# A change to a kernel

A Trainium2 kernel in raw Bass. Each change is traced through the code before it is run; then its result is given, and at the end why.

## The inputs

From the reference program:

~~~python
D_MODEL = 1024
BATCH = 1
SEQ = 1024
DEPTH = 2
DEC_BATCH = 8
DEC_SEQ = 8
PAST_LEN = 2048
PAGE_SIZE = 128
N_A_LAYERS = DEPTH // 2
N_B_LAYERS = DEPTH - N_A_LAYERS
A_HEADS = 8
A_DQK = D_MODEL // 16
A_DV = D_MODEL // A_HEADS
A_CHUNK = 64
A_F_BIAS_LO = 3.0
A_F_BIAS_HI = 6.0
B_HEADS = 8
B_D_NOPE = 128
B_D_ROPE = 64
B_D_V = 128
B_KV_RANK = D_MODEL // 4
B_Q_RANK = D_MODEL // 2
Q_BLOCK = 128
ROPE_THETA = 10000.0
ATTN_SCALE = (B_D_NOPE + B_D_ROPE) ** -0.5
N_EXPERTS = 16
N_GROUPS = 4
EXPERTS_PER_GROUP = N_EXPERTS // N_GROUPS
TOP_K = 2
D_EXPERT = D_MODEL // 2
MOE_BLOCK = 128
ALPHA = (2 * DEPTH) ** 0.25
BETA = (8 * DEPTH) ** -0.25
EPS = 1e-6
kernel_name = 'yoco_mlstm_mla_grouped_moe_decoder_step'
f32 = jnp.float32
~~~

The reference program's inputs, by name, type and shape:

~~~text
x_prompt: float32 [1, 1024, 1024]
x_sample: float32 [8, 8, 1024]
cache_latent: float32 [160, 128, 256]
cache_krope: float32 [160, 128, 64]
page_table: int32 [8, 16]
state_C: float32 [1, 8, 8, 64, 128]
state_n: float32 [1, 8, 8, 64]
state_m: float32 [1, 8, 8]
c_prompt: float32 [1, 1024]
c_sample: float32 [8, 1024]
ada_w: float32 [2, 1024, 6144]
ada_b: float32 [2, 6144]
ln_g: float32 [2, 2, 1024]
ln_b: float32 [2, 2, 1024]
a_w_in: float32 [1, 1024, 3088]
a_b_gates: float32 [1, 16]
a_norm_g: float32 [1, 1024]
a_w_out: float32 [1, 1024, 1024]
b_w_kv_a: float32 [1024, 320]
b_kv_norm_g: float32 [256]
b_w_uk: float32 [256, 8, 128]
b_w_uv: float32 [256, 8, 128]
b_w_dq: float32 [1, 1024, 512]
b_q_norm_g: float32 [1, 512]
b_w_uq: float32 [1, 512, 1536]
b_w_o: float32 [1, 1024, 1024]
router_w: float32 [1024, 16]
router_b: float32 [16]
e_w_gate: float32 [2, 16, 1024, 512]
e_w_up: float32 [2, 16, 1024, 512]
e_w_down: float32 [2, 16, 512, 1024]
~~~

## The kernel

This version passes the check below. Parts that the changes do not touch are left out, as marked.

~~~python
from contextlib import ExitStack
import math
import numpy as np
import concourse.bass as bass
from concourse import mybir
F32 = mybir.dt.float32
F32R = mybir.dt.float32r
I32 = mybir.dt.int32
ALU = mybir.AluOpType
ACT = mybir.ActivationFunctionType
AX = mybir.AxisListType.X
P = 128
D = 1024
KD = D // P
HALF = 512
SEQ = 1024
BATCHES, STEPS = 8, 8
NSAMP = BATCHES * STEPS
N = SEQ + NSAMP
PT = SEQ // P
TILES = PT + 1
# ... lines 22 to 33 left out
KVW = 2 * PAGE + PAGE + KVR
E, GROUPS, PER = 16, 4, 4
# ... lines 36 to 42 stand in the diff
SCALE = float(NOPE + ROPE) ** -0.5
NEG = -1.0e30
# ... lines 45 to 47 left out
def rows_of(t):
    return NSAMP if t is TILES - 1 else P
def load_mods(eng, g, dst, layer, which, sample, sem):
    at = (layer * 6 + which) * D
    if not sample:
        eng.dma_start(dst[:, :], g.mods[0:1, at:at + D].broadcast_to([P, D])).then_inc(sem, 16)
# ... lines 54 to 57 left out
def keep_warm(T, g, dst, n):
    for _ in range(n):
        T.matmul(dst, g.ident[:], g.ident[:], start=True, stop=True, skip_group_check=True)
def stage_front(nc, g):
    CHUNKS = A_IN // HALF
    PIECE = 4 * HALF
    RING = 3
    with nc.cleanup_on_exit(), ExitStack() as ctx:
        def sb(n, s, d=F32):
            return ctx.enter_context(nc.sbuf_tensor(f"in_{n}", s, d))
        def sem(n):
            return nc.alloc_semaphore(f"in_{n}")
# ... lines 70 to 91 left out
        psG = ctx.enter_context(nc.psum_tensor("in_psG", [P, 2, HALF], F32))
        psA = ctx.enter_context(nc.psum_tensor("in_psA", [P, HALF], F32))
        s_gw, s_gh, s_T, s_xT, s_h, s_hh, s_hl, s_hi, s_lo, s_mm, s_ev, s_gm, s_ge, s_gt, s_gc = (sem(x) for x in (
# ... lines 95 to 97 left out
        s_x = [sem(f"x_loaded{j}") for j in range(5)]
# ... lines 99 to 101 left out
        s_st = [sem("stored_even"), sem("stored_odd"), sem("stored_sample")]
# ... lines 103 to 114 left out
        at = [g.x_at + 6 * D * 4, mods_at]
# ... lines 116 to 156 left out
        def _(sp):
# ... lines 158 to 186 left out
            def spread(dst, src):
# ... lines 188 to 196 left out
            for c in range(CHUNKS):
                for t in range(TILES):
                    n, slot = rows_of(t), t % 2 if t < PT else 2
# ... lines 200 to 726 left out
def stage_mlstm(nc, g):
    ORDER = (0, PT) + tuple(range(1, PT))
    LAST = len(ORDER) - 1
    S = ORDER.index(PT)
    with nc.cleanup_on_exit(), ExitStack() as ctx:
        def sb(n, s, d=F32):
            return ctx.enter_context(nc.sbuf_tensor(f"m_{n}", s, d))
        def sem(n):
            return nc.alloc_semaphore(f"m_{n}")
# ... lines 736 to 770 left out
        psY = ctx.enter_context(nc.psum_tensor("m_psY", [P, 4, P], F32))
# ... lines 772 to 779 left out
        s_cs, s_st, s_dec = sem("state_loaded"), sem("states_stored"), sem("state_decayed")
        s_rows, s_mean, s_ss, s_dev = (sem(x) for x in ("norm_rows_loaded", "out_mean", "out_squares", "out_deviation"))
        s_kz, s_kwz = sem("batch_keys_zeroed"), sem("keys_by_batch")
        s_w = [sem(f"out_w_loaded{k}") for k in range(KD)]
        s_ng, s_side, s_hi, s_lo, s_mh, s_ml, s_out = (sem(x) for x in (
            "out_norm_loaded", "out_side_loaded", "out_w_upper", "out_w_lower", "mix_upper", "mix_lower", "tile_projected"))
# ... lines 786 to 1231 left out
        def _(v):
# ... lines 1233 to 1248 left out
            def weigh(i):
                s = i % 2
                v.wait_ge(s_sel, i + 1)
                v.wait_ge(s_S, i + 1)
                for b in range(2):
                    V.tensor_tensor(ex[:, s, b:H:2, :], ex[:, s, b:H:2, :],
                                    psT[:, b, :].rearrange("p (h s) -> p h s", h=4), ALU.mult)
                v.drain()
                v.sem_inc(s_P, 1)
# ... lines 1258 to 1355 left out
def stage_out_proj(nc, g, layer, weight, x_prompt, x_sample):
    with nc.cleanup_on_exit(), ExitStack() as ctx:
        def sb(n, s, d=F32):
            return ctx.enter_context(nc.sbuf_tensor(f"o{layer}_{n}", s, d))
        def sem(n):
            return nc.alloc_semaphore(f"o{layer}_{n}")
# ... lines 1362 to 1371 left out
        scale, shift = sb("scale", [P, D]), sb("shift", [P, D])
# ... lines 1373 to 1381 left out
        s_eps, s_ss = sem("eps_ready"), sem("squares_summed")
# ... lines 1383 to 1393 left out
        READ = 1 if EARLY else 0
# ... lines 1395 to 1398 left out
        s_hi, s_lo, s_ld, s_gate, s_rw, s_mh, s_ml, s_Y, s_read, s_mean, s_sd, s_h2, s_T, s_hT, s_R, s_done = (
# ... lines 1400 to 1404 left out
        s_sample, s_fill = sem("sample_mods_loaded"), sem("rows_filled")
        s_st = [sem("h2_stored0"), sem("h2_stored1")]
# ... lines 1407 to 1411 left out
        def _(sp):
# ... lines 1413 to 1431 left out
            sp.dma_start(rw[:, :, 0:E], g.router_w.rearrange("(k p) e -> p k e", p=P)).then_inc(s_rw, 16)
# ... lines 1433 to 1438 left out
            for which, dst in ((GATE1, gateS), (SCALE2, scaleS), (SHIFT2, shiftS)):
                load_mods(sp, g, dst, layer, which, True, s_sample)
            for t in range(TILES):
# ... lines 1442 to 1455 stand in the diff
            def project(t, ks):
# ... lines 1457 to 1523 left out
        def _(act):
# ... lines 1525 to 1530 left out
            def deviation(t):
# ... lines 1532 to 1683 left out
def stage_experts(nc, g, layer):
    with nc.cleanup_on_exit(), ExitStack() as ctx:
        def sb(n, s, d=F32):
            return ctx.enter_context(nc.sbuf_tensor(f"e{layer}_{n}", s, d))
        def sem(n):
            return nc.alloc_semaphore(f"e{layer}_{n}")
# ... lines 1690 to 1699 left out
        raw = [raw_gate_up[:, 0, :], raw_gate_up[:, 1, :], raw_down[:]]
# ... lines 1701 to 1707 stand in the diff
        psG = ctx.enter_context(nc.psum_tensor(f"e{layer}_psG", [P, 2, FE], F32))
        psH = ctx.enter_context(nc.psum_tensor(f"e{layer}_psH", [P, FT, P], F32))
        psY = ctx.enter_context(nc.psum_tensor(f"e{layer}_psY", [P, 2, HALF], F32))
# ... lines 1711 to 1714 left out
        s_tok, s_ask, s_x, s_xt, s_xh, s_xl, s_xu = (sem(n) for n in (
            "tokens_ready", "rows_asked", "rows_gathered", "rows_turned", "xT_upper", "xT_lower", "xT_half_used"))
        s_silu, s_hid, s_ht, s_hh, s_hl, s_out, s_st, s_end = (sem(n) for n in (
            "silu_ready", "hidden_ready", "hidden_turned", "hT_upper", "hT_lower", "y_out", "y_stored", "passed"))
        s_ld, s_e, s_oh, s_cnt, s_num, s_tab = (sem(x) for x in (
# ... lines 1720 to 1725 stand in the diff
        def scratch(n, shape, d=F32):
            t = nc.alloc_sbuf_tensor_at(f"e{layer}_{n}", shape, d, offset=at[0])
            at[0] += -(-math.prod(shape[1:]) * 4 // 32) * 32
            return t
        sh3 = [P, TILES, E]
        rb, counts = scratch("bias", [P, E]), scratch("counts", [P, P + TILES])
# ... lines 1732 to 1737 left out
        both, place = scratch("both", [P, TILES + 1, E], F32R), scratch("place", sh3)
        before, every = scratch("before", [P, P], F32R), scratch("every", [P, P], F32R)
        more, least = scratch("more", [P, E, TILES]), scratch("least", [P, E, TILES])
        upto, summed = scratch("upto", [P, E, E]), scratch("summed", [P, E, E])
# ... lines 1742 to 1754 stand in the diff
                                     partf[:, 1, k * TILES + lo:k * TILES + hi].unsqueeze(2).broadcast_to(shape),
                                     ALU.is_equal)
        def slots(eng, body):
            used = table(eng, g.slots_used, 0)
            with eng.Fori(0, SLOTS - 1) as b:
                with eng.If(used > b + 1):
                    body(b)
                with eng.Else():
                    eng.sem_inc(s_end, 1)
        @block.sync
        def _(sp):
# ... lines 1766 to 1768 left out
            def load(z, b):
                with sp.If(table(sp, g.slot_fresh, b) > 0):
                    e = table(sp, g.slot_expert, b) + layer * E
                    sp.wait_ge(s_lo[z], b * PIECES + PIECES)
                    fetch(z, e)
                with sp.Else():
                    sp.wait_ge(s_raw[z], b * 16)
                    sp.sem_inc(s_raw[z], 16)
                sp.drain()
# ... lines 1778 to 1785 left out
            def slot(b):
                load(DOWN, b + 1)
                load(UP, b + 2)
                load(GATE, b + 3)
# ... lines 1790 to 1803 left out
        def _(po):
# ... lines 1805 to 1821 stand in the diff
            def turn_x(b):
                pe.wait_ge(s_x, 16 * b + 16)
# ... lines 1824 to 1851 left out
            def turn_hidden(b):
                pe.wait_ge(s_hid, b + 2)
                for f in range(FT):
                    mm = T.transpose(psH[:, f, :], hid[:, f * P:(f + 1) * P], g.ident[:])
# ... lines 1856 to 1862 stand in the diff
                        mm = piece(psY[:, y2, :], hh, hl, DOWN, c, 1,
                                   lambda k: slice(k * D + y2 * HALF, k * D + (y2 + 1) * HALF))
                mm.then_inc(s_used[DOWN], 1)
            def slot(b):
                pe.wait_ge(s_xl, b * 2 + 2)
                turn_x(b + 1)
                up(b)
                pe.wait_ge(s_silu, b + 1)
                gate(b + 1, 0)
                turn_hidden(b)
                gate(b + 1, 1)
                down(b)
# ... lines 1875 to 1884 left out
            keep_warm(T, g, psG[:, 1, 0:P], 26)
            pe.wait_ge(s_slot, 1)
# ... lines 1887 to 1898 stand in the diff
            slots(pe, slot)
            last = table(pe, g.slots_used, 0) - 1
# ... lines 1901 to 1904 left out
        def _(act):
# ... lines 1906 to 1910 left out
            def renew(z, b, fresh, used, pieces=range(PIECES)):
                with act.If(fresh > 0):
                    act.wait_ge(s_used[z], used)
# ... lines 1914 to 1919 left out
            def silu(b):
                act.wait_ge(s_used[GATE], b + 1)
                S.activation(hid[:], psG[:, 0, :], ACT.Silu).then_inc(s_silu, 1)
            def copy_hidden(b):
                act.wait_ge(s_ht, b + 1)
# ... lines 1925 to 1936 stand in the diff
                if not first:
                    store(b - 1)
                act.wait_ge(s_xt, b + 2)
                act.wait_ge(s_xu, b + 1)
                copy_x(0)
                renew(DOWN, b, now, b + 1, range(2))
                act.wait_ge(s_used[UP], b + 1)
                copy_x(1)
                renew(DOWN, b, now, b + 1, range(2, PIECES))
                copy_hidden(b)
# ... lines 1947 to 1954 stand in the diff
            S.copy(before[:], g.tri[:, 2, :])
# ... lines 1956 to 1962 left out
            copy_x(1)
# ... lines 1964 to 1987 stand in the diff
            V = nc.vector
# ... lines 1989 to 2012 left out
            def slot(b):
                now, soon = (table(v, g.slot_fresh, b + j) for j in range(2))
                renew(GATE, b + 1, soon)
                lower_x(b + 1, 0)
                renew(DOWN, b, now, range(1))
                multiply(b)
                lower_x(b + 1, 1)
                renew(DOWN, b, now, range(1, 3))
                lower_hidden(b)
                renew(DOWN, b, now, range(3, PIECES))
                renew(UP, b + 1, soon)
# ... lines 2024 to 2084 left out
            def weigh():
                V.tensor_tensor(ws[:], g.weight[:, 0, :], g.weight[:, 1, :], ALU.add)
                v.drain()
                V.reciprocal(ws[:], ws[:])
# ... lines 2089 to 2094 stand in the diff
                total = psY[:, 0, TILES * E:(TILES + 1) * E]
                V.tensor_tensor(more[:], total.unsqueeze(2).broadcast_to([P, E, TILES]), least[:], ALU.is_gt)
# ... lines 2097 to 2113 left out
                places = desti[:].rearrange("p k t -> p (k t)")
# ... lines 2115 to 2120 left out
                ids = counts[:, P:P + TILES].unsqueeze(2).broadcast_to([P, TILES, SLOTS])
                V.tensor_tensor(hot_slot[:].rearrange("p k t s -> p (k t) s"),
                                counts[:, 0:SLOTS].unsqueeze(1).broadcast_to(by_slot),
# ... lines 2124 to 2130 stand in the diff
                hot_rows(V, 1, 0, 5).then_inc(s_row, 1)
                hot_rows(V, 1, 5, TILES).then_inc(s_row, 1)
            def tables():
                V.tensor_scalar(slotf[:], slotf[:], float(E - 1), None, ALU.min)
# ... lines 2135 to 2141 stand in the diff
                v.drain()
# ... lines 2143 to 2150 left out
            tables_of_counts()
# ... lines 2152 to 2157 stand in the diff
                            g.count_up[:].unsqueeze(2).broadcast_to([P, TABLE, E]), ALU.is_le)
# ... lines 2159 to 2162 left out
            lower(GATE, 0, range(3))
# ... lines 2164 to 2171 stand in the diff
            v.sem_inc(s_split, 1)
            last = table(v, g.slots_used, 0) - 1
            renew(DOWN, last, table(v, g.slot_fresh, last))
            multiply(last)
            lower_hidden(last)
def stage_combine(nc, g, layer, last):
    with nc.cleanup_on_exit(), ExitStack() as ctx:
        def sb(n, s, d=F32):
# ... lines 2180 to 2210 stand in the diff
            if last:
                for t in range(PT):
                    sp.wait_ge(s_x, t + 1)
                    sp.dma_start(g.y_prompt[t * P:(t + 1) * P, :], g.x[:, t, :]).then_inc(s_st, 16)
                sp.wait_ge(s_x, TILES)
                sp.dma_start(g.y_sample, g.x[0:NSAMP, PT, :]).then_inc(s_st, 16)
# ... lines 2217 to 2233 stand in the diff
            pe.wait_ge(s_low, 1)
            for t in range(PT):
                par = t % 2
                pe.wait_ge(s_diag, t + 1)
                pe.wait_ge(s_cen, t + 1)
                if t >= 2:
                    pe.wait_ge(s_x, t - 1)
                for a in range(2):
                    cols = slice(a * HALF, (a + 1) * HALF)
                    T.matmul(psN[:, par, cols], ones[:], both_rows[:, cols], start=True, stop=False)
                    T.matmul(psN[:, par, cols], diag[:, par, :], g.x[:, t, cols], start=False, stop=True).then_inc(s_mm, 1)
# ... lines 2245 to 2256 stand in the diff
                    act.wait_ge(s_mm, 2 * t + a + 1)
                    S.copy(g.x[:, t, cols], psN[:, t % 2, cols])
                act.drain()
                act.sem_inc(s_x, 1)
            S.activation(junk[:, 0:1], g.ones[:, 0:1], ACT.Sqrt)
# ... lines 2262 to 2269 stand in the diff
                S.activation(junk[0:n, :], zr[0:n, t % RING, :], ACT.Square, bias=nmean[0:n, par:par + 1],
                             accum_out=ssq[0:n, par:par + 1])
                act.drain()
                act.sem_inc(s_ss, 1)
# ... lines 2274 to 2281 stand in the diff
                if t >= 1:
                    out(t - 1)
        @block.vector
        def _(v):
            V = nc.vector
            V.memset(lb33[:], 0.0)
# ... lines 2288 to 2306 stand in the diff
                v.drain()
                V.scalar_tensor_tensor(out=z, in0=g.x[0:n, t, :], scalar=ALPHA, in1=z, op0=ALU.mult, op1=ALU.add,
# ... lines 2309 to 2312 left out
                v.sem_inc(s_mean, 1)
            def centred(t):
                n, par = rows_of(t), t % 2
                V.scalar_tensor_tensor(out=g.x[0:n, t, :], in0=zr[0:n, t % RING, :], scalar=nmean[0:n, par:par + 1],
                                       in1=lg[0:n, :], op0=ALU.add, op1=ALU.mult).then_inc(s_cen, 1)
            def reciprocal(t):
                n, par = rows_of(t), t % 2
                d = sd[0:n, par:par + 1]
                v.wait_ge(s_dev, t + 1)
                V.reciprocal(d, d).then_inc(s_rec, 1)
# ... lines 2323 to 2331 stand in the diff
                    gated(t + 1)
                if t == 0:
# ... lines 2334 to 2341 stand in the diff
            V.scalar_tensor_tensor(out=g.x[0:n, PT, :], in0=g.x[0:n, PT, :], scalar=sd[0:n, par:par + 1], in1=lbS[:],
                                   op0=ALU.mult, op1=ALU.add)
            v.drain()
            v.wait_ge(s_x, PT)
            v.sem_inc(s_x, 1)
def stage_combine_latents(nc, g):
# ... lines 2348 to 2350 left out
    with nc.cleanup_on_exit(), ExitStack() as ctx:
        def sb(n, s, d=F32):
            return ctx.enter_context(nc.sbuf_tensor(f"l_{n}", s, d))
        def sem(n):
            return nc.alloc_semaphore(f"l_{n}")
# ... lines 2356 to 2371 left out
        scale, shift = sb("scale", [P, D]), sb("shift", [P, D])
# ... lines 2373 to 2388 left out
        s_vT, s_vec, s_up, s_low, s_braw, s_bup, s_blow = (sem(x) for x in (
# ... lines 2390 to 2408 stand in the diff
            load_mods(sp, g, gateS, 0, GATE2, True, s_gateS)
            load_mods(sp, g, scale, 1, SCALE1, True, s_mods)
            sp.dma_start(lg[0:NSAMP, :], g.ln_g[1:2, :].broadcast_to([NSAMP, D])).then_inc(s_ln, 16)
            sp.dma_start(lb[0:NSAMP, :], g.ln_b[1:2, :].broadcast_to([NSAMP, D])).then_inc(s_ln, 16)
            def keep(i):
                t, n = i, rows_of(i)
                sp.wait_ge(s_zn, i + 1)
                sp.dma_start(g.x_kept[t * P:t * P + n, :], g.x[0:n, t, :]).then_inc(s_kept[i % 2], 16)
            def store(i):
                t, n, par = i, rows_of(i), i % 2
                sp.wait_ge(s_nrm, i + 1)
                sp.dma_start(g.lat[t * P:t * P + n, :], lat[0:n, par, :]).then_inc(s_st[par], 16)
                sp.dma_start(g.krope[t * P:t * P + n, :], kr[0:n, par, 0, :]).then_inc(s_st[par], 16)
            for i in range(TILES):
# ... lines 2423 to 2431 left out
                if i >= 2:
                    sp.wait_ge(s_T, 2 * (i - 1))
                    sp.wait_ge(s_kept[i % 2], 16 * (i // 2))
                    sp.dma_start(g.x[:, i - 2, :], g.w_uq[i - 2:i - 1].rearrange("o p n -> (o p) n")
                                 ).then_inc(g.s_first[i - 2], 16)
            store(LAST)
            keep(LAST)
            sp.wait_ge(s_st[0], 32 * (PT // 2 + 1))
            sp.wait_ge(s_st[1], 32 * (PT // 2))
            sp.wait_ge(s_kept[0], 16 * (PT // 2 + 1))
# ... lines 2442 to 2459 stand in the diff
            pe.wait_ge(g.s_l_rows, 64)
# ... lines 2461 to 2467 left out
            def turn(i, z):
                t, n = i, rows_of(i)
                pe.wait_ge(s_zn, i + 1)
# ... lines 2471 to 2533 left out
            mm.then_inc(s_mm, 1)
# ... lines 2535 to 2537 left out
        def _(act):
# ... lines 2539 to 2541 left out
            def upper(k):
                act.wait_ge(s_vec, 1)
                act.wait_ge(g.s_l_raw, 32)
                S.activation(whk[:, k, :], raw[:, k, 0:KVA], ACT.Copy, scale=feat[:, 0, k:k + 1])
# ... lines 2546 to 2556 stand in the diff
                S.activation(sd[0:n, par:par + 1], sd[0:n, par:par + 1], ACT.Sqrt).then_inc(s_dev, 1)
            def normalise_x(i):
                t, n, par = i, rows_of(i), i % 2
                act.wait_ge(s_off, i + 1)
                z = g.x[0:n, t, :]
                S.activation(z, z, ACT.Identity, bias=off[0:n, par:par + 1], scale=sd[0:n, par:par + 1]
                             ).then_inc(s_zn, 1)
# ... lines 2564 to 2579 left out
            def back(i):
# ... lines 2581 to 2587 left out
                act.drain()
# ... lines 2589 to 2598 stand in the diff
            normalise_x(0)
            copy_turned(0, 0)
# ... lines 2601 to 2607 stand in the diff
            act.drain()
            act.sem_inc(s_bup, 1)
            deviation(1)
            normalise_x(1)
            for i in range(TILES):
                if i == PT:
                    act.wait_ge(s_hT, 1)
# ... lines 2615 to 2622 stand in the diff
                    back(i - 1)
                if i + 2 < TILES:
                    deviation(i + 2)
# ... lines 2626 to 2632 left out
        def _(v):
# ... lines 2634 to 2649 left out
            def lower(k):
# ... lines 2651 to 2656 left out
                v.drain()
# ... lines 2658 to 2668 stand in the diff
                    v.wait_ge(g.s_l_gate, 16)
                V.tensor_tensor(z, z, (gateS if t == PT else gate)[0:n, :], ALU.mult).then_inc(s_gated, 1)
                v.drain()
# ... lines 2672 to 2678 stand in the diff
                    V.bn_stats(stats[0:n, a, :], z[:, a * HALF:(a + 1) * HALF])
# ... lines 2680 to 2682 left out
                V.tensor_scalar(sd[0:n, par:par + 1], mv[0:n, par, 1:2], EPS, None, ALU.add).then_inc(s_var, 1)
            def offset(i):
                n, par = rows_of(i), i % 2
                d = sd[0:n, par:par + 1]
                v.wait_ge(s_dev, i + 1)
# ... lines 2688 to 2782 left out
def stage_attend(nc, g):
# ... lines 2784 to 2787 left out
    with nc.cleanup_on_exit(), ExitStack() as ctx:
        def sb(n, s, d=F32):
            return ctx.enter_context(nc.sbuf_tensor(f"a_{n}", s, d))
        def sem(n):
            return nc.alloc_semaphore(f"a_{n}")
# ... lines 2793 to 3144 left out
        def _(act):
# ... lines 3146 to 3182 left out
            def head(pair, par2, more=True):
                h = pair * 2 + par2
                kind = list(tiles(par2))
                def exp(t, i, c):
                    par, (at, parts) = t % 2, banks(par2, t)
                    act.wait_ge(s_max, h * TILE_COUNT + t + 1)
                    if i is None:
                        if c >= 1:
                            S.activation(alpha[:, c % 2:c % 2 + 1], dS[:], ACT.Exp)
                        S.activation(pb[:, par, 0:HALF], psS[:, at, :], ACT.Exp, bias=nm[:, par:par + 1],
                                     scale=SCALE, accum_out=rsum[:, par:par + 1])
# ... lines 3194 to 3461 left out
def constants():
# ... lines 3463 to 3484 left out
    o["trig_feat"] = np.concatenate([cos, cos, -sin, sin], 1)[SEQ:].T
# ... lines 3486 to 3491 stand in the diff
CONST_SHAPES = {k: (v.shape, v.dtype) for k, v in constants().items()}
RESIDENT = ("ident", "tri", "lmask", "qmask", "smask", "zmask", "count_down", "count_up", "steps")
def build(nc, ins, const, outs, stages=99):
    g = Shared()
    g.x_prompt = ins["x_prompt"]
# ... lines 3497 to 3533 left out
    g.const = const
    ctx = ExitStack()
    with ctx:
        def dram(n, s, d=F32):
            return nc.dram_tensor(n, s, d, kind="Internal").ap()
        def sb(n, s, d=F32):
            return ctx.enter_context(nc.sbuf_tensor(n, s, d))
        g.mods = dram("mods", [9, 12 * D])
        g.qkvo = dram("qkvo", [N, A_IN])
# ... lines 3543 to 3549 stand in the diff
        g.x = sb("x", [P, TILES, D])
# ... lines 3551 to 3562 left out
        g.count_up = g.resident["count_up"]
# ... lines 3564 to 3570 stand in the diff
        with ExitStack() as gated:
            def gsb(n, s):
                return gated.enter_context(nc.sbuf_tensor(n, s, F32))
# ... lines 3574 to 3588 left out
            with nc.sbuf_tensor("mixT0", [P, KD, N], F32) as g.mixT, nc.psum_tensor("o0_ps", [P, 2, D], F32) as g.o_ps:
# ... lines 3590 to 3609 left out
        with nc.sbuf_tensor("mixT1", [P, KD, N], F32) as g.mixT:
            with ExitStack() as attending:
                def asb(n, s):
                    return attending.enter_context(nc.sbuf_tensor(n, s, F32))
# ... lines 3614 to 3617 left out
                g.s_first = [attending.enter_context(nc.semaphore(f"first_weights{h}")) for h in range(H)]
# ... lines 3619 to 3631 left out
def kernel(**inputs):
# ... lines 3633 to 3638 left out
    table = constants()
    const = {k: nc.dram_tensor(f"const_{k}", v.shape, mybir.dt.from_np(v.dtype), kind="ExternalInput").ap()
# ... lines 3641 to 3657 left out
~~~

## The check

Each version is built for the chip and then run in the instruction-level simulator with its race detector on. The run must end, and the outputs must be finite and agree with the reference within bounds. A version can fail by a data race, a semaphore race, a deadlock, NaN or inf, wrong values, a read of memory that it has not written, or a refusal by the build. The simulator fills memory that was never written with NaN and refuses most reads of bytes that still belong to an earlier tile. The race detector takes semaphore waits and drains, with what follows from them, as order. Queue order serves between TensorE's matmuls and transposes, except in the row-tile case below; on another engine it does not order a compute instruction's write after an earlier compute instruction's read, whatever the distance. It also counts as data races, when nothing orders them, two engines on one PSUM bank and 32-partition quadrant, reads included; two matmuls from different row tiles of one tiling mode into one bank and quadrant; and two Pool instructions in which different Q7 cores both read or both write the same 16 partitions, the cores being counted from each operand's start partition. A wait on an engine's compute instruction covers its earlier compute instructions. Most reads of SBUF or PSUM bytes last written under another tensor's name are refused, padding included.

## Change 1, to the kernel above

~~~diff
--- before.py
+++ after.py
@@ -36,7 +36,6 @@
 FE = 512
 FT = FE // P
 SLOTS = (2 * N + E * (P - 1)) // P
-FULL = 2 * N // P
 TABLE = SLOTS + 3
 ALPHA = 4.0 ** 0.25
 EPS = 1e-6
@@ -1442,14 +1441,13 @@
                 n = rows_of(t)
                 sp.wait_ge(s_h2, t + 1)
                 sp.dma_start(g.h2[t * P:t * P + n, :], h2[0:n, t % 2, :]).then_inc(s_st[t % 2], 16)
-                first = FULL + 2 * t
-                if layer == 0 and first < SLOTS:
-                    more = min(2, SLOTS - first) * P
-                    sp.dma_start(g.yrows[first * P:first * P + more, :], g.x_prompt[0:more, :]).then_inc(s_fill, 16)
+                if layer == 0:
+                    for j in range(2):
+                        sp.dma_start(g.ysum[j][t * P:(t + 1) * P, :], g.const["zeros"]).then_inc(s_fill, 16)
             sp.wait_ge(s_st[0], 16 * (PT // 2 + 1))
             sp.wait_ge(s_st[1], 16 * (PT // 2))
             if layer == 0:
-                sp.wait_ge(s_fill, 16 * -(-(SLOTS - FULL) // 2))
+                sp.wait_ge(s_fill, 16 * 2 * TILES)
         @block.tensor
         def _(pe):
             T = nc.tensor
@@ -1701,7 +1699,8 @@
         wh = sb("wh", [P, 3, UNIT], F32R)
         routing_at = nc.sbuf_base + UNIT * 4
         wl = sb("wl", [P, 3, UNIT], F32R)
-        tokens, tok = sb("tokens", [P, SLOTS], I32), sb("tok", [P, 1], I32)
+        tokens, tok = sb("tokens", [P, SLOTS], I32), sb("tok", [P, 2], I32)
+        row_weight, places = sb("row_weight", [P, SLOTS]), sb("places", [P, SLOTS], I32)
         xg = sb("xg", [P, D])
         y = sb("y", [P, D])
         psX = ctx.enter_context(nc.psum_tensor(f"e{layer}_psX", [P, KD, P], F32))
@@ -1720,6 +1719,8 @@
             "side_loaded", "exp_ready", "choices", "counted", "tokens_summed", "tables_ready"))
         s_low_tri, s_slot, s_row = (sem(x) for x in ("triangle_ready", "slots_ready", "rows_ready"))
         s_split = sem("weights_all_split")
+        s_norm, s_hw, s_wsum, s_rw, s_added, s_last = (sem(x) for x in (
+            "weights_of_choices", "marks_weighted", "row_weights_summed", "row_weights_ready", "rows_added", "last_rows_added"))
         block = ctx.enter_context(nc.Block())
         GATE, UP, DOWN = range(3)
         at = [routing_at]
@@ -1742,13 +1743,15 @@
         blocks, ends, tmp = scratch("blocks", [P, E]), scratch("ends", [P, E]), scratch("start", [P, E])
         destf, desti = scratch("dest_float", [P, 2, TILES]), scratch("dest_whole", [P, 2, TILES], I32)
         parti, partf = scratch("part_whole", [P, 2, 2 * TILES], I32), scratch("part_float", [P, 2, 2 * TILES])
-        hot_slot, hot_row = scratch("hot_slot", [P, 2, TILES, SLOTS], F32R), scratch("hot_row", [P, 2, TILES, P], F32R)
+        hot_slot, hot_row = scratch("hot_slot", [P, 2, TILES, SLOTS]), scratch("hot_row", [P, 2, TILES, P], F32R)
+        hot_id, hot_weight = scratch("hot_id", [P, 2, TILES, SLOTS], F32R), scratch("hot_weight", [P, 2, TILES, SLOTS])
+        row_at, spread = scratch("row_at", [P, 1]), scratch("spread", [P, SLOTS])
         full = scratch("full", [P, TABLE, E])
         slotf, fresh, taken = (scratch(n, [P, TABLE]) for n in ("slot_float", "fresh", "taken"))
         assert at[0] <= routing_at + 2 * UNIT * 4
         def table(eng, t, at):
             most = E - 1 if t is g.slot_expert else SLOTS
-            return eng.value_load(t[0:1, bass.ds(at, 1)], min_val=1 if t is g.slots_used else 0, max_val=most)
+            return eng.value_load(t[0:1, bass.ds(at, 1)], min_val=2 * N // P if t is g.slots_used else 0, max_val=most)
         def hot_rows(v, k, lo, hi):
             shape = [P, hi - lo, P]
             return v.tensor_tensor(hot_row[:, k, lo:hi, :], counts[:, 0:P].unsqueeze(1).broadcast_to(shape),
@@ -1805,17 +1808,42 @@
             def gather(rows):
                 nc.gpsimd.indirect_dma_start(xg[:], None, g.h2, bass.IndirectOffsetOnAxis(rows, axis=0)
                                              ).then_inc(s_x, 16)
+            def add_rows(b, landed, count):
+                nc.gpsimd.tensor_copy(tok[:, 1:2], places[:, bass.ds(b, 1)])
+                po.drain()
+                po.wait_ge(s_out, b + 4)
+                po.sem_inc(s_ask, 1)
+                nc.gpsimd.indirect_dma_start(g.ysum[layer], bass.IndirectOffsetOnAxis(tok[:, 1:2], axis=0), y[:], None,
+                                             compute_op=ALU.add).then_inc(landed, 16)
+                po.wait_ge(landed, count)
+                po.sem_inc(s_added, 1)
             po.wait_ge(s_tok, 1)
             gather(tokens[:, 0:1])
+            po.wait_ge(s_norm, 1)
+            nc.gpsimd.tensor_tensor(hot_weight[:].rearrange("p k t s -> p (k t) s"),
+                                    hot_slot[:].rearrange("p k t s -> p (k t) s"),
+                                    g.weight[:].rearrange("p k t -> p (k t)").unsqueeze(2).broadcast_to([P, 2 * TILES, SLOTS]),
+                                    ALU.mult).then_inc(s_hw, 1)
             po.wait_ge(s_tab, 1)
             def slot(b):
                 po.wait_ge(s_x, 16 * b + 16)
-                nc.gpsimd.tensor_copy(tok[:], tokens[:, bass.ds(b + 1, 1)])
+                nc.gpsimd.tensor_copy(tok[:, 0:1], tokens[:, bass.ds(b + 1, 1)])
                 po.drain()
                 po.wait_ge(s_xt, b + 1)
                 po.sem_inc(s_ask, 1)
-                gather(tok[:])
-            slots(po, slot)
+                gather(tok[:, 0:1])
+            po.wait_ge(s_rw, 1)
+            used = table(po, g.slots_used, 0)
+            slot(0)
+            slot(1)
+            with po.Fori(0, SLOTS - 3) as b:
+                with po.If(used > b + 3):
+                    slot(b + 2)
+                    add_rows(b, s_st, 16 * b + 16)
+                with po.Else():
+                    po.sem_inc(s_end, 1)
+            for j in (3, 2, 1):
+                add_rows(used - j, s_last, 64 - 16 * j)
         @block.tensor
         def _(pe):
             T = nc.tensor
@@ -1856,7 +1884,7 @@
                 mm.then_inc(s_ht, 1)
             def down(b):
                 pe.wait_ge(s_hl, b + 1)
-                pe.wait_ge(s_out, b + 1)
+                pe.wait_ge(s_out, b + 3)
                 for c in range(PIECES):
                     pe.wait_ge(s_lo[DOWN], b * PIECES + PIECES + c + 1)
                     for y2 in range(2):
@@ -1887,12 +1915,18 @@
             for j, (k, lo, hi) in enumerate(((0, 0, TILES), (1, 0, 5), (1, 5, TILES))):
                 pe.wait_ge(s_row, j + 1)
                 for t in range(lo, hi):
-                    mm = T.matmul(psH[:, 0, 0:SLOTS], hot_row[:, k, t, :], hot_slot[:, k, t, :],
+                    mm = T.matmul(psH[:, 0, 0:SLOTS], hot_row[:, k, t, :], hot_id[:, k, t, :],
                                   start=(k == 0 and t == 0), stop=(k == 1 and t == TILES - 1))
             mm.then_inc(s_num, 1)
             keep_warm(T, g, psG[:, 1, 0:P], 11)
             turn_x(0)
-            keep_warm(T, g, psG[:, 1, 0:P], 3)
+            pe.wait_ge(s_hw, 1)
+            pe.wait_ge(s_tok, 1)
+            for k in range(2):
+                for t in range(TILES):
+                    mm = T.matmul(psH[:, 1, 0:SLOTS], hot_row[:, k, t, :].bitcast(F32), hot_weight[:, k, t, :],
+                                  start=(k == 0 and t == 0), stop=(k == 1 and t == TILES - 1))
+            mm.then_inc(s_wsum, 1)
             gate(0, 0)
             gate(0, 1)
             pe.wait_ge(s_tab, 1)
@@ -1925,12 +1959,11 @@
                 S.copy(hh[:], psH[:]).then_inc(s_hh, 1)
             def store(b):
                 act.wait_ge(s_used[DOWN], b + 2)
-                act.wait_ge(s_st, 16 * b + 32)
+                act.wait_ge(s_added, b + 2)
                 for z in range(2):
-                    S.copy(y[:, z * HALF:(z + 1) * HALF], psY[:, z, :])
+                    S.activation(y[:, z * HALF:(z + 1) * HALF], psY[:, z, :], ACT.Copy, scale=row_weight[:, bass.ds(b, 1)])
                 act.drain()
                 act.sem_inc(s_out, 1)
-                act.dma_start(g.yrows[bass.ds(b * P, P), :], y[:]).then_inc(s_st, 16)
             def slot(b, first=False):
                 now, soon = (table(act, g.slot_fresh, b + j) for j in range(2))
                 renew(GATE, b + 1, soon, b + 1)
@@ -1947,8 +1980,8 @@
                 renew(UP, b + 1, soon, b + 1, range(2))
                 silu(b + 1)
                 renew(UP, b + 1, soon, b + 1, range(2, PIECES))
-            act.sem_inc(s_st, 32)
-            act.sem_inc(s_out, 1)
+            act.sem_inc(s_added, 2)
+            act.sem_inc(s_out, 3)
             for z in range(3):
                 act.sem_inc(s_hi[z], PIECES)
             S.activation(sc[:], g.logits[:], ACT.Exp, scale=-1.0).then_inc(s_e, 1)
@@ -1964,24 +1997,19 @@
             silu(0)
             act.wait_ge(s_tab, 1)
             used = table(act, g.slots_used, 0)
-            with act.If(used > 1):
-                slot(0, True)
-            with act.Else():
-                act.sem_inc(s_end, 1)
+            act.wait_ge(s_rw, 1)
+            slot(0, True)
             with act.Fori(1, SLOTS - 1) as b:
                 with act.If(used > b + 1):
                     slot(b)
                 with act.Else():
                     act.sem_inc(s_end, 1)
             last = used - 1
-            with act.If(used > 1):
-                store(act.value_load(g.slots_used[0:1, 0:1], min_val=2, max_val=SLOTS) - 2)
-            with act.Else():
-                act.sem_inc(s_end, 1)
+            store(used - 2)
             renew(DOWN, last, table(act, g.slot_fresh, last), last + 1)
             copy_hidden(last)
             store(last)
-            act.wait_ge(s_st, used * 16 + 32)
+            act.wait_ge(s_added, used + 2)
             act.sem_inc(s_end, 1)
         @block.vector
         def _(v):
@@ -2089,6 +2117,9 @@
                 v.drain()
                 for k in range(2):
                     V.tensor_tensor(g.weight[:, k, :], g.weight[:, k, :], ws[:], ALU.mult)
+                V.tensor_scalar(row_at[:], counts[:, P:P + 1], float(N), None, ALU.add)
+                v.drain()
+                V.memset(g.weight[NSAMP:P, :, TILES - 1:TILES], 0.0).then_inc(s_norm, 1)
             def count():
                 v.wait_ge(s_cnt, 1)
                 counted = psY[:, 0, 0:TILES * E].rearrange("p (t e) -> p t e", e=E)
@@ -2124,7 +2155,7 @@
                                 partf[:, 0, :].unsqueeze(2).broadcast_to(by_slot), ALU.is_equal)
                 v.drain()
                 for k in range(2):
-                    V.tensor_tensor(hot_slot[:, k, :, :], hot_slot[:, k, :, :].bitcast(F32), ids, ALU.mult)
+                    V.tensor_tensor(hot_id[:, k, :, :], hot_slot[:, k, :, :], ids, ALU.mult)
                 v.drain()
                 v.sem_inc(s_slot, 1)
                 hot_rows(V, 0, 0, TILES).then_inc(s_row, 1)
@@ -2135,7 +2166,6 @@
                 V.memset(fresh[:, 0:1], 1.0)
                 V.tensor_tensor(taken[:], ends[:, E - 1:E].broadcast_to([P, TABLE]), g.count_up[:], ALU.is_gt)
                 V.tensor_copy(g.slots_used[:], ends[:, E - 1:E])
-                V.tensor_copy(g.dest[:], destf[:])
                 v.drain()
                 V.tensor_copy(g.slot_expert[:], slotf[:])
                 V.tensor_tensor(fresh[:, 1:], slotf[:, 1:], slotf[:, 0:TABLE - 1], ALU.is_gt)
@@ -2152,6 +2182,7 @@
             choose()
             marked_sums(sc, g.weight[:])
             count()
+            weigh()
             v.wait_ge(s_num, 1)
             V.tensor_scalar(tokens[:], psH[:, 0, 0:SLOTS], float(N), None, ALU.add).then_inc(s_tok, 1)
             V.tensor_tensor(full[:], ends[:].unsqueeze(1).broadcast_to([P, TABLE, E]),
@@ -2164,8 +2195,12 @@
             lower_x(0, 0)
             lower_x(0, 1)
             lower(GATE, 0, range(3, PIECES))
-            weigh()
+            v.wait_ge(s_wsum, 1)
+            V.tensor_copy(row_weight[:], psH[:, 1, 0:SLOTS])
+            V.tensor_scalar(spread[:], psH[:, 0, 0:SLOTS], 0.0, row_at[:], ALU.is_ge, ALU.mult)
             v.drain()
+            V.scalar_tensor_tensor(out=places[:], in0=psH[:, 0, 0:SLOTS], scalar=float(N), in1=spread[:],
+                                   op0=ALU.add, op1=ALU.add).then_inc(s_rw, 1)
             lower(UP, 0)
             slots(v, slot)
             v.drain()
@@ -2180,31 +2215,37 @@
             return ctx.enter_context(nc.sbuf_tensor(f"c{layer}_{n}", s, d))
         def sem(n):
             return nc.alloc_semaphore(f"c{layer}_{n}")
-        RING = 4
+        RING = 6
         zr, junk = sb("z", [P, RING, D]), sb("squares", [P, D])
         total, nmean, ssq, sd = (sb(n, [P, 2]) for n in ("total", "minus_mean", "sum_squares", "sd"))
         eps, diag = sb("eps", [P, 1]), sb("diagonal", [P, 2, P])
         lg, lbS, gate = sb("lg", [P, D]), sb("lb_sample", [NSAMP, D]), sb("gate", [P, 2, D])
         lb33, both_rows, ones = sb("lb33", [P, D]), sb("lb_rows", [P, D], F32R), sb("ones_copy", [P, P], F32R)
-        ya, yb = sb("ya", [P, RING, D]), sb("yb", [P, RING, D])
         psN = ctx.enter_context(nc.psum_tensor(f"c{layer}_psN", [P, 2, D], F32))
         s_zero, s_lb, s_lg, s_lbS, s_gate, s_gateS, s_row, s_low = (sem(x) for x in (
             "rows_zeroed", "lb_loaded", "lg_loaded", "lb_sample_loaded", "gate_loaded", "gate_sample_loaded",
             "lb_upper", "lb_lower"))
-        s_first, s_both, s_mean, s_ss, s_dev, s_cen, s_rec, s_diag, s_mm, s_x, s_st = (sem(x) for x in (
-            "first_weighted", "both_summed", "mean_ready", "squares_summed", "deviation", "centred", "reciprocal",
+        s_mean, s_ss, s_dev, s_cen, s_rec, s_diag, s_mm, s_x, s_st = (sem(x) for x in (
+            "mean_ready", "squares_summed", "deviation", "centred", "reciprocal",
             "diagonal_ready", "scaled", "x_ready", "y_stored"))
-        s_g = [sem(f"rows_gathered{r}") for r in range(RING)]
+        s_g = [sem(f"rows_loaded{t}") for t in range(TILES)]
         block = ctx.enter_context(nc.Block())
+        def load(eng, t):
+            n, r = rows_of(t), t % RING
+            eng.dma_start(zr[0:n, r, :], g.ysum[layer][t * P:t * P + n, :]).then_inc(s_g[t], 16)
         @block.sync
         def _(sp):
             r = 2 * layer + 1
+            load(sp, 0)
+            load(sp, 1)
             load_mods(sp, g, gate[:, 0, :], layer, GATE2, False, s_gate)
             sp.wait_ge(s_zero, 1)
             sp.dma_start(lb33[0:1, :], g.ln_b[r:r + 1, :]).then_inc(s_lb, 16)
             sp.dma_start(lb33[32:33, :], g.ln_b[r:r + 1, :]).then_inc(s_lb, 16)
-            sp.wait_ge(s_g[0], 32)
+            sp.wait_ge(s_g[0], 16)
             sp.dma_start(lg[:], g.ln_g[r:r + 1, :].broadcast_to([P, D])).then_inc(s_lg, 16)
+            for t in range(2, RING):
+                load(sp, t)
             sp.wait_ge(s_cen, 1)
             load_mods(sp, g, gate[:, 1, :], layer, GATE2, True, s_gateS)
             sp.dma_start(lbS[:], g.ln_b[r:r + 1, :].broadcast_to([NSAMP, D])).then_inc(s_lbS, 16)
@@ -2217,17 +2258,9 @@
                 sp.wait_ge(s_st, 16 * TILES)
         @block.gpsimd
         def _(po):
-            def gather(t):
-                n, r = rows_of(t), t % RING
-                for k, y in enumerate((ya, yb)):
-                    nc.gpsimd.indirect_dma_start(y[0:n, r, :], None, g.yrows,
-                                                 bass.IndirectOffsetOnAxis(g.dest[0:n, k, t:t + 1], axis=0)
-                                                 ).then_inc(s_g[r], 16)
-            for t in range(RING):
-                gather(t)
             for t in range(RING, TILES):
-                po.wait_ge(s_both, t - RING + 1)
-                gather(t)
+                po.wait_ge(s_cen, t - RING + 1)
+                load(po, t)
         @block.tensor
         def _(pe):
             T = nc.tensor
@@ -2245,12 +2278,6 @@
         @block.scalar
         def _(act):
             S = nc.scalar
-            def first(t):
-                n, r = rows_of(t), t % RING
-                act.wait_ge(s_g[r], 32 * (t // RING) + 32)
-                if t >= RING:
-                    act.wait_ge(s_cen, t - RING + 1)
-                S.activation(zr[0:n, r, :], ya[0:n, r, :], ACT.Copy, scale=g.weight[0:n, 0, t:t + 1]).then_inc(s_first, 1)
             def out(t):
                 for a in range(2):
                     cols = slice(a * HALF, (a + 1) * HALF)
@@ -2262,8 +2289,6 @@
             S.copy(ones[:], g.ones[:])
             act.wait_ge(s_lb, 32)
             S.copy(both_rows[:], lb33[:]).then_inc(s_row, 1)
-            for t in range(3):
-                first(t)
             for t in range(TILES):
                 n, par = rows_of(t), t % 2
                 act.wait_ge(s_mean, t + 1)
@@ -2274,8 +2299,6 @@
                 act.wait_ge(s_ss, t + 1)
                 S.activation(sd[0:n, par:par + 1], ssq[0:n, par:par + 1], ACT.Sqrt, bias=eps[0:n, :], scale=1.0 / D
                              ).then_inc(s_dev, 1)
-                if t + 3 < TILES:
-                    first(t + 3)
                 if t < PT:
                     act.wait_ge(s_rec, t + 1)
                     S.activation(diag[:, par, :], g.ident[:], ACT.Copy, scale=sd[:, par:par + 1]).then_inc(s_diag, 1)
@@ -2288,19 +2311,13 @@
             V.memset(eps[:], EPS)
             v.drain()
             v.sem_inc(s_zero, 1)
-            def both(t):
-                n, r = rows_of(t), t % RING
-                z = zr[0:n, r, :]
-                v.wait_ge(s_first, t + 1)
-                V.scalar_tensor_tensor(out=z, in0=yb[0:n, r, :], scalar=g.weight[0:n, 1, t:t + 1], in1=z,
-                                       op0=ALU.mult, op1=ALU.add).then_inc(s_both, 1)
             def gated(t):
                 n, z = rows_of(t), zr[0:rows_of(t), t % RING, :]
                 if t == PT:
                     v.wait_ge(s_gateS, 16 * BATCHES)
                 else:
                     v.wait_ge(s_gate, 16)
-                v.drain()
+                v.wait_ge(s_g[t], 16)
                 V.tensor_tensor(z, z, gate[0:n, t // PT, :], ALU.mult)
             def residual(t):
                 n, par, z = rows_of(t), t % 2, zr[0:rows_of(t), t % RING, :]
@@ -2323,9 +2340,7 @@
             v.wait_ge(s_row, 1)
             V.tensor_tensor(both_rows[32:33, :], lb33[32:33, :], both_rows[32:33, :].bitcast(F32), ALU.subtract
                             ).then_inc(s_low, 1)
-            both(0)
             gated(0)
-            both(1)
             for t in range(TILES):
                 residual(t)
                 if t + 1 < TILES:
@@ -2334,8 +2349,6 @@
                     v.wait_ge(s_lg, 16)
                 centred(t)
                 reciprocal(t)
-                if t + 2 < TILES:
-                    both(t + 2)
             v.wait_ge(s_lbS, 16)
             v.drain()
             n, par = NSAMP, PT % 2
@@ -2390,19 +2403,25 @@
             "rows_turned", "features_ready", "w_upper", "w_lower", "raw_in_bias", "bias_upper", "bias_lower"))
         s_gateS, s_ln, s_mods, s_side, s_wdq = (sem(x) for x in (
             "gate_sample_loaded", "norm_loaded", "mods_loaded", "side_loaded", "wdq_loaded"))
-        s_first, s_gated, s_mid, s_var, s_dev, s_off, s_zn, s_h = (sem(x) for x in (
-            "first_weighted", "gated", "y_used", "variance", "deviation", "offset_ready", "normalised_x",
+        s_gated, s_mid, s_var, s_dev, s_off, s_zn, s_h = (sem(x) for x in (
+            "gated", "y_used", "variance", "deviation", "offset_ready", "normalised_x",
             "h_ready"))
-        s_g = [sem("rows_gathered0"), sem("rows_gathered1")]
+        s_g = [sem(f"rows_loaded{i}") for i in range(TILES)]
         s_T, s_xh, s_xl, s_mm, s_ss, s_ms, s_root, s_nrm, s_post, s_out, s_cql, s_hT, s_hTc = (sem(x) for x in (
             "turned", "x_upper", "x_lower", "projected", "squares_summed", "mean_squares", "roots", "normalised",
             "latents_turned", "latents_out", "cq_lower", "h_turned", "h_copied"))
         s_st = [sem("rows_stored0"), sem("rows_stored1")]
         s_kept = [sem("x_kept0"), sem("x_kept1")]
         block = ctx.enter_context(nc.Block())
+        def rows_y(i):
+            return y[0:rows_of(i), i // 2 % 2, i % 2, :]
+        def load(eng, i):
+            eng.dma_start(rows_y(i), g.ysum[0][i * P:i * P + rows_of(i), :]).then_inc(s_g[i], 16)
         @block.sync
         def _(sp):
-            sp.wait_ge(s_g[0], 32)
+            for i in range(4):
+                load(sp, i)
+            sp.wait_ge(s_g[0], 16)
             sp.dma_start(gkv[:], g.kv_norm_g.broadcast_to([P, KVR])).then_inc(s_side, 16)
             sp.dma_start(gq[:], g.q_norm_g.broadcast_to([P, QR])).then_inc(s_side, 16)
             sp.dma_start(trig[:], g.const["trig_tok"]).then_inc(s_side, 16)
@@ -2442,18 +2461,9 @@
             sp.wait_ge(s_kept[1], 16 * (PT // 2))
         @block.gpsimd
         def _(po):
-            def gather(i):
-                t, n = i, rows_of(i)
-                for k in range(2):
-                    nc.gpsimd.indirect_dma_start(y[0:n, i % 2, k, :], None, g.yrows,
-                                                 bass.IndirectOffsetOnAxis(g.dest[0:n, k, t:t + 1], axis=0)
-                                                 ).then_inc(s_g[i % 2], 16)
-            gather(0)
-            po.wait_ge(s_g[0], 32)
-            gather(1)
-            for i in range(2, TILES):
-                po.wait_ge(s_mid, i - 1)
-                gather(i)
+            for i in range(4, TILES):
+                po.wait_ge(s_mid, i - 3)
+                load(po, i)
         @block.tensor
         def _(pe):
             T = nc.tensor
@@ -2546,11 +2556,6 @@
                 S.activation(whq[:, k, :], raw[:, k, KVA:], ACT.Copy, scale=gain[:, k:k + 1])
                 act.drain()
                 act.sem_inc(s_up, 1)
-            def first(i):
-                t, n = i, rows_of(i)
-                act.wait_ge(s_g[i % 2], 32 * (i // 2) + 32)
-                S.activation(y[0:n, i % 2, 0, :], y[0:n, i % 2, 0, :], ACT.Copy,
-                             scale=g.weight[0:n, 0, t:t + 1]).then_inc(s_first, 1)
             def deviation(i):
                 n, par = rows_of(i), i % 2
                 act.wait_ge(s_var, i + 1)
@@ -2589,10 +2594,8 @@
                 act.sem_inc(s_out, 1)
             for k in range(3):
                 upper(k)
-            first(0)
             for k in range(3, 5):
                 upper(k)
-            first(1)
             for k in range(5, 6):
                 upper(k)
             deviation(0)
@@ -2601,7 +2604,6 @@
             copy_turned(0, 1)
             for k in range(6, KD):
                 upper(k)
-            first(2)
             act.wait_ge(s_braw, KD)
             S.copy(both_rows[:, 0:KVA], flatL[0:33, 0:KVA])
             S.copy(both_rows[:, KVA:], flatC[0:33, :])
@@ -2615,8 +2617,6 @@
                     S.copy(hT, psQ[:, i % 2, :].rearrange("p (k t) -> p k t", k=KD)).then_inc(s_hTc, 1)
                 if i >= 1:
                     squares(i - 1)
-                if i + 3 < TILES:
-                    first(i + 3)
                 if i + 1 < TILES:
                     copy_turned(i + 1, 0)
                 if i >= 1:
@@ -2658,11 +2658,8 @@
                 v.sem_inc(s_low, 1)
             def gated(i):
                 t, n = i, rows_of(i)
-                z = y[0:n, i % 2, 0, :]
-                v.wait_ge(s_first, i + 1)
-                V.scalar_tensor_tensor(out=z, in0=y[0:n, i % 2, 1, :], scalar=g.weight[0:n, 1, t:t + 1], in1=z,
-                                       op0=ALU.mult, op1=ALU.add)
-                v.drain()
+                z = rows_y(i)
+                v.wait_ge(s_g[i], 16)
                 if t == PT:
                     v.wait_ge(s_gateS, 16 * BATCHES)
                 else:
@@ -2672,7 +2669,7 @@
             def middle(i):
                 t, n, par = i, rows_of(i), i % 2
                 z = g.x[0:n, t, :]
-                V.scalar_tensor_tensor(out=z, in0=z, scalar=ALPHA, in1=y[0:n, par, 0, :], op0=ALU.mult, op1=ALU.add)
+                V.scalar_tensor_tensor(out=z, in0=z, scalar=ALPHA, in1=rows_y(i), op0=ALU.mult, op1=ALU.add)
                 v.drain()
                 v.sem_inc(s_mid, 1)
                 for a in range(2):
@@ -3486,6 +3483,7 @@
     o["trig_cos"] = np.concatenate([cos] * 4, 1)[:SEQ].T
     o["trig_sin"] = np.concatenate([sin, -sin] * 2, 1)[:SEQ].T
     o = {k: np.ascontiguousarray(v, dtype=np.float32) for k, v in o.items()}
+    o["zeros"] = np.zeros((P, D), np.float32)
     ids = np.arange(TILES * P).reshape(TILES, P).T - N
     o["counts"] = np.concatenate([np.broadcast_to(np.arange(P)[None], (P, P)), ids], 1).astype(np.float32)
     return o
@@ -3543,7 +3541,7 @@
         g.MD = dram("M_by_chunk", [TILES, H, P])
         g.interD = dram("inter_by_chunk", [TILES, H, P])
         g.h2 = dram("h2", [N + 1, D])
-        g.yrows = dram("yrows", [SLOTS * P, D])
+        g.ysum = [dram(f"y_summed{j}", [(TILES + 1) * P, D]) for j in range(2)]
         g.x_kept = dram("x_kept", [N, D])
         g.x_done = dram("x_done", [N, D])
         g.x_at = -(-nc.sbuf_base // 32) * 32
@@ -3564,7 +3562,6 @@
         g.steps = g.resident["steps"]
         g.logits = sb("logits", [P, TILES, E])
         g.weight = sb("weight", [P, 2, TILES])
-        g.dest = sb("dest", [P, 2, TILES], I32)
         g.slot_expert = sb("slot_expert", [P, TABLE], I32)
         g.slot_fresh = sb("slot_fresh", [P, TABLE], I32)
         g.slots_used = sb("slots_used", [P, 1], I32)
~~~

### Trace

1. Hunks in order.
- `FULL` goes.
- out_proj: layer 0 zeroes `ysum[j]` tile by tile on `s_fill`.
- experts: `tok` two wide; new `row_weight`, `places`, six semaphores; scratch `hot_id`, `hot_weight`, `row_at`, `spread`; `hot_slot` F32; `table` minimum 17.
- Pool: `add_rows`, `hot_weight` product, new loop.
- PE: `down` waits `b + 3`; second matmul group into `psH[:, 1, 0:SLOTS]`.
- ACT: `store` scales by `row_weight`, waits `s_added`, no store DMA; `If(used > 1)` removed.
- DVE: `weigh` moved, `row_at`, `g.weight` memset, `row_weight`, `places`; `g.dest` gone.
- combine: `RING` 6, `load` into `zr`; `ya`, `yb`, `first`, `both`, `s_first`, `s_both` gone.
- combine_latents: `rows_y` over four `y` planes, loads on `s_g[i]`, `first` gone.
- constants: `zeros`. build: `ysum` of `(TILES + 1) * P` rows replaces `yrows`.

2. Zeroing. TILES = 9. t=0 writes rows 0..127, t=4 rows 512..639, t=8 rows 1024..1151, in both tensors. That is 18 DMAs, and the wait `16 * 2 * TILES` = 288 agrees. Source `g.const["zeros"]` is [128, 1024], the same shape as each destination. `ysum` has 1280 rows, so rows 1152..1279 get nothing here. Question: does anything touch them?

3. Values of `places`. `ids` is token − N with N = 1088, so `counts[:, P]` is p − 1088 and `row_at` = p. A filled row has `psH[:, 0]` negative, `is_ge` gives 0, and the place is the token. An empty row has psH 0, `is_ge` 1, `spread` = p, and the place is 1088 + p. For p = 0 that is 1088; for p = 63, 1151; for p = 64, 1152; for p = 127, 1215. All are inside 1280 and distinct within one DMA, so the duplicate-index loss does not arise. Rows 1152..1215 are addressed by every empty row with p ≥ 64.

4. Are there such empty rows? 2N = 2176 is exactly 17 slots, so unless all 16 experts have counts that are multiples of 128, some last slots are partly empty, and their empty rows sit at the high partitions. The add is `indirect_dma_start(g.ysum[layer], ..., compute_op=ALU.add)`. The Trainium skill, on DMA, states that an accumulating DMA reads its destination and writes it later. So bytes of rows 1152..1215 are read before any write. The only writers of `ysum` in the diff are the zero fill (to 1151) and these adds. The row is NaN in the simulator; NaN + 0 stays NaN. The combine loads read only rows up to 1087, so the outputs themselves would not carry it. The finding is the read of unwritten DRAM.

5. Semaphores of the experts stage. `s_out` starts at 3, and store(b) brings it to b+4. add(b) waits b+4; down(b) waits b+3, meaning store(b−1). `s_added` starts at 2; store(b) waits b+2, meaning add(b−1). The final wait `used + 2` is met. `s_last` counts for j = 3, 2, 1 are 16, 32, 48. These agree.

6. Pool loop. used is 17..32. slot(0), slot(1), then b = 0 gives slot(2), add(0); the last pass, b = used−4, gives slot(used−2), add(used−4); the tail adds used−3, used−2, used−1. slot(b+2) needs turn_x(b+2), behind down(b), behind store(b−1), behind add(b−2), which Pool has already issued and awaited. No cycle. `tok[:, 1:2]` is rewritten only after `landed`.

7. Start order. DVE's `weigh` gives `s_norm`; Pool issues its gather after `s_tok` and then the product, giving `s_hw`; PE waits `s_hw` and `s_tok` before writing `psH[:, 1]`, so DVE's read of the same bank for `tokens` is past. `start=True` clears bits, not the data of `psH[:, 0]`, so the later reads of `psH[:, 0]` keep their values. DVE reads after `s_wsum`. The memset of `g.weight[NSAMP:P]` follows a drain.

8. `spread` is read by the last `places` instruction with no drain behind it, and its bytes are scratch over `wl`. The printed sizes before it sum to 22,944 bytes plus hidden ones, beyond the 16,384 of UP, so it lies in DOWN. DOWN is lowered after `lower_x(1, 0)`, which needs ACT's copy, and ACT passed `wait_ge(s_rw, 1)` first. That orders it. The hidden scratch lines prevent a full total against the assertion.

9. combine_latents. load(4) goes to the plane of tile 0 and waits `s_mid` ≥ 1, raised after the drain behind middle(0)'s read. load(8) waits 5, middle(4). Closed.

10. combine. load(6) writes `zr[:, 0]` after `s_cen` ≥ 1. Readers of that plane for tile 0 are DVE (gated, residual, centred) and ACT's `S.activation(junk..., zr..., ACT.Square)`. ACT starts Square(0) on `s_mean` ≥ 1. DVE's centred(0) has no wait on `s_ss` or `s_dev`; the first such wait is in `reciprocal(0)`, after `s_cen` is raised. So nothing orders Square(0) before the DMA write. Earlier, ACT itself rewrote `zr` in `first`, behind its own drain; that order went with it. This is a second fault, an unordered access in layer 1.

11. Weighing. The unwritten rows are read by the layer 0 expert stage on any realistic routing, well before the layer 1 combine. The `zr` race comes later. Whether the simulator counts an accumulate's destination read is the uncertainty; if it does not, the race is what remains. Forecast: failure, first by the read of `ysum` rows never written, with a data race as the alternative.

Verdict before the run: it reads memory that it has not written, or goes out of bounds (chance of passing: 7 in 100).

### Result

The version failed with a data race.

~~~text
RaceCondition: Single-core race (core 0)
WRITE(c1_z) without proper synchronization with prior op READ(c1_z) which is Activation instruction #1677, but this WRITE is only synchronized with Activation instructions through #1676. The current op is SDMA packets on SWDGE queue 0 (qPoolDynamic) engines 0,1,2,3,4,5,6,7,8,9,10,11,12,13,14,15 (#188 on engine 0).
Prior Instruction I-16648 : ACT Activation wait:S[c1_mean_ready]>=1 out=[dt.float32@c1_squares_set:[[1024, 128], [1, 1024]], dt.float32@c1_sum_squares_set:[[2, 128], [1, 1]]] in=[dt.float32@c1_z_set:[[6144, 128], [1, 1024]], dt.float32@c1_minus_mean_set:[[2, 128], [1, 1]], 1, 0] func=ActivationFunctionType.Square 
Current Instruction I-16579 :  PL DMACopy wait:S[c1_centred]>=1 out=[dt.float32@c1_z_set:[[6144, 128], [1, 1024]]] in=[dt.float32@y_summed1_set+786432:[[1024, 128], [1, 1024]]] queue=qPoolDynamic mode=Copy oob_is_err=True cce_op=AluOpType.bypass single_packet=False ant_dge_precooked=False  update:S[c1_rows_loaded6]+=16
~~~

## Trying a fix

Step 10 found this fault. The WRITE is `load(po, 6)`, waiting only for `c1_centred` >= 1; the READ is ACT's `Square` on `c1_z`, instruction #1677, while the wait reaches ACT only through #1676. The load must also wait for `s_ss`, raised behind ACT's drain.

~~~diff
--- before.py
+++ after.py
@@ -2261,4 +2261,5 @@
             for t in range(RING, TILES):
                 po.wait_ge(s_cen, t - RING + 1)
+                po.wait_ge(s_ss, t - RING + 1)
                 load(po, t)
         @block.tensor
~~~

Loads 6, 7 and 8 now wait for `s_ss` at 1, 2 and 3, so ACT's reads of tiles 0, 1 and 2 are finished, while `s_cen` still covers the Vector reads. Those squares need only loads 0 to 2, so no cycle arises, and no space is added. The run reached layer 1 despite the unwritten rows of step 4. Left-out lines and the final comparison of values, not yet reached, remain the risk. Chance of passing: 85 in 100.

The patched version passed the check.

The pass confirms that `po.wait_ge(s_ss, t - RING + 1)` closes the reported race and hides no further failure in this check; the patched version was not run on a chip. It cures the fault. Only the overlap of loads 6, 7 and 8 with unfinished squares goes, and that overlap was unsafe. Rows 1152 to 1215 of `ysum` are still not zeroed; the pass does not show otherwise.

## Why change 1 failed

The rule that decides the case comes from the check: waits and drains, with what follows from them, are the order between engines. An increment by DVE vouches for ACT's read only if DVE's increment was itself ordered after that read, by a wait of its own or through another engine. The Trainium skill's overview likewise calls unsynchronised concurrent access to one memory a real hazard.

Before the change the gathers filled `ya` and `yb`, and ACT rewrote `zr` itself in `first`, behind the drain that follows its Square.

On a chip a delayed ACT could square bytes of the new tile. DVE runs `gated(1)` and `centred(0)` first, so the window is likely narrow; not run.

The trace in hindsight. Step 10 reached the exact pair; step 11 ranked it second, and step 4 misled the forecast. Step 4 said "The finding is the read of unwritten DRAM", which assumed that the check refuses an accumulate's read of its destination. The patched version keeps those adds and that zero fill unchanged, so its pass shows that the check did not refuse them here. The row arithmetic stands: the combine loads stop at row 1087, so what rows 1152 to 1215 hold reaches no output.

Before the run, the printed code already separated the two. The `zr` pair lacks order whatever the routing, whereas step 11 itself called the accumulate's read "the uncertainty". A fault that follows from printed waits alone deserved the first rank.

To carry over. When a DMA takes over refilling a ring buffer that an engine used to rewrite itself, list every engine that still uses the old plane and check that the refill is ordered after each use, directly or through other waits: here DVE's `s_cen` did not cover ACT's Square.
